# A change to a kernel

A Trainium2 kernel in raw Bass. Each change is traced through the code before it is run; then its result is given, and at the end why.

## The inputs

From the reference program:

~~~python
D_MODEL = 1024
BATCH = 1
SEQ = 256
DEPTH = 2
HEAD_DIM = 64
ATT_HEADS = D_MODEL // HEAD_DIM
ATT_WIDTH = ATT_HEADS * HEAD_DIM
ROT_DIM = HEAD_DIM // 4
ROPE_THETA = 500000.0
DILATED_PATTERNS = ((128, 1), (512, 4), (2048, 16))
MAX_REACH = 2048
Q_BLOCK = 128
SSM_WIDTH = D_MODEL // 2
SSM_GROUP = 16
SSM_GROUPS = SSM_WIDTH // SSM_GROUP
SSM_STATE = 64
POOL_WIDTH = 2 * D_MODEL
POOL_WINDOWS = (2, 4, 8, 16)
POOL_GROUP = POOL_WIDTH // len(POOL_WINDOWS)
EVEN_IN = 4 * ATT_WIDTH + 2 * SSM_WIDTH
EVEN_OUT = ATT_WIDTH + SSM_WIDTH
ODD_IN = 2 * POOL_WIDTH
N_EVEN = (DEPTH + 1) // 2
N_ODD = DEPTH // 2
RMS_EPS = 1e-6
RET_HEAD_DIM = 128
RET_WIDTH = D_MODEL // 2
RET_HEADS = RET_WIDTH // RET_HEAD_DIM
HGRN_HEAD_DIM = 128
HGRN_WIDTH = D_MODEL - RET_WIDTH
HGRN_HEADS = HGRN_WIDTH // HGRN_HEAD_DIM
MIX_WIDTH = RET_WIDTH + HGRN_WIDTH
IN_WIDTHS = [RET_WIDTH] * 4 + [HGRN_WIDTH] * 5
IN_COLS = sum(IN_WIDTHS)
RET_CHUNK = 128
HGRN_CHUNK = 64
ROPE_BASE = 10000.0
def setup_inputs(seed=0):
    out = dict(first_inputs(seed))
    for name, value in second_inputs(seed + 1).items():
        if name != "x":
            out[name + "_2"] = value
    return out
def setup_inputs(seed=0):
    import zlib
    import numpy as np
    out = dict(_drawn_inputs(seed))
    spreads = {}
    factors = {'ssm_a_re': 8.0,
     'ssm_glu_b': 5.917,
     'norm1_g_2': 2.822,
     'ret_norm_g_2': 6.363,
     'hgrn_norm_g_2': 6.573,
     'lower_bounds_2': 8.0,
     'norm2_g_2': 4.292,
     'final_norm_g_2': 2.832}
    for name, (base, spread) in spreads.items():
        noise = np.random.default_rng([zlib.crc32(name.encode()), seed]).standard_normal(out[name].shape)
        drawn = base * np.exp(spread * noise) if base else spread * noise
        out[name] = __import__('jax').numpy.asarray(drawn.astype(out[name].dtype))
    for name, factor in factors.items():
        out[name] = (out[name] * factor).astype(out[name].dtype)
    return out
~~~

## The kernel

This version passes the check below. Parts that the changes do not touch are left out, as marked.

~~~python
from contextlib import ExitStack
import math
import numpy as np
import concourse.bass as bass
from concourse import mybir
F32 = mybir.dt.float32
F32R = mybir.dt.float32r
U8 = mybir.dt.uint8
ALU = mybir.AluOpType
ACT = mybir.ActivationFunctionType
X = mybir.AxisListType.X
P = 128
S = 256
D = 1024
NT = S // P
DC = D // P
HEADS, HD = 16, 64
# ... lines 18 to 21 left out
SB = S // SL
# ... lines 23 to 26 left out
NE, CAP, FF = 16, 32, 1024
# ... lines 28 to 36 left out
VEC = {}
# ... lines 38 to 45 left out
CON = {}
# ... lines 47 to 58 left out
    mult = (d <= 128).astype(float) + ((d % 4 == 0) & (d <= 512)) + ((d % 16 == 0) & (d <= 2048))
# ... lines 60 to 97 left out
class Chain:
    def __init__(self, eng, sem):
        self.eng, self.sem, self.n = eng, sem, 0
    def go(self, ins):
        self.n += 1
        ins.then_inc(self.sem, 1)
    def settle(self):
        self.eng.wait_ge(self.sem, self.n)
    def link(self, ins):
        self.go(ins)
        self.settle()
def build(nc, a, out):
    with ExitStack() as ctx:
        def sb(name, shape, dt=F32):
            return ctx.enter_context(nc.sbuf_tensor(name, shape, dt))
        def sem(name):
            return ctx.enter_context(nc.semaphore(name))
        WORK = 17920
        shared = [("ring", [P, RING, SLOT]), ("xs", [P, NT, D]), ("xT", [P, DC, S]), ("work", [P, WORK])]
        with ExitStack() as names:
            ring, xs, xT, work = [names.enter_context(nc.sbuf_tensor(n, shape, F32)) for n, shape in shared]
        ring_r, xs_r, xT_r, work_r = [sb(n + "_parts", shape, F32R) for n, shape in shared]
        x = sb("x", [P, NT, D])
        row = sb("row", [P, D])
        vec = sb("vec", [P, NVEC])
        con = sb("con", [P, NCON])
        ssq = sb("ssq", [P, NT])
        std = sb("std", [P, NT])
        rstd = sb("rstd", [P, NT])
        DP = [ctx.enter_context(nc.psum_tensor(f"dense{i}", [P, 2, 512], F32)) for i in range(2)]
        WB = [ctx.enter_context(nc.psum_tensor(f"bank{i}", [P, 512], F32)) for i in range(4)]
        def vc(name, c=None):
            lo, hi = VEC[name]
            return vec[:, lo:hi] if c is None else vec[:, lo + c:lo + c + 1]
        def cn(name):
            lo, hi = CON[name]
# ... lines 134 to 170 left out
        eps = sb("eps", [P, 1])
# ... lines 172 to 176 left out
        scale = area(15872, "p (h i n) -> p h i n", h=2, i=NT, n=P)
# ... lines 178 to 202 left out
        x_lo2 = work_r[:, 4096:6144].rearrange("p (c i s) -> p c i s", c=DC, i=NT)
# ... lines 204 to 238 left out
        stat = sb("stat", [P, 8, 8])
# ... lines 240 to 271 left out
        unit_done = sem("unit_done")
# ... lines 273 to 301 left out
        def slot_of(u, parts=None):
            _, k, n = units[u]
            of = lambda mem, t, at=0: mem[:, ring_slot(t), at:at + k * n].rearrange("p (k n) -> p k n", k=k)
# ... lines 305 to 321 left out
        x_in = [sem(f"x_in{i}") for i in range(NT)]
        vec_in = sem("vec_in")
        bmat_in = sem("bmat_in")
        cmat_in = sem("cmat_in")
        pool_in = sem("pool_in")
        row_in = sem("row_in")
        act_own, dve_own, pool_own = sem("act_own"), sem("dve_own"), sem("pool_own")
# ... lines 329 to 335 stand in the diff
        eps_set = sem("eps_set")
        gated = sem("gated")
        pv_done = sem("pv_done")
        rope_done = sem("rope_done")
        frac_ready = sem("frac_ready")
        phi_ready = sem("phi_ready")
        bpow_ready = sem("bpow_ready")
# ... lines 343 to 373 left out
        out_sent = sem("out_sent")
# ... lines 375 to 418 left out
        final_done = sem("final_done")
# ... lines 420 to 424 left out
        def _(sp):
            sp.dma_start(vec[:], a["vectors"]).then_inc(vec_in, 16)
            for i in range(NT):
                sp.dma_start(x[:, i, :], a["x"][0][i * P:(i + 1) * P, :]).then_inc(x_in[i], 16)
            sp.dma_start(con[:], a["constants"]).then_inc(small_in, 16)
            def load(u):
                src, k, n = units[u]
                if free_at(place[u]):
                    sp.wait_ge(unit_done, free_at(place[u]))
                sp.dma_start(slot_of(u), src).then_inc(landed[slot_no[u]], 16)
            for u in range(FIRST2[0]):
                load(u)
            for l in range(2):
# ... lines 438 to 441 left out
                def load_moe(e, j, turn=None):
                    u = MOE[l] + j
                    s = slot_no[u]
                    if turn is not None:
                        sp.wait_ge(unit_done, turn * (6 * TURN_E) + (u - WHEEL + 1))
                    elif j >= WHEEL:
                        sp.wait_ge(unit_done, u - WHEEL + 1)
                    elif s >= RING:
                        sp.wait_ge(gm_sb, 4 * (l + 1))
                    else:
                        sp.wait_ge(unit_done, free_at(place[u]))
# ... lines 453 to 459 left out
                        dst = slot_mem(s).rearrange("p (q n) -> p q n", q=2)
                    sp.dma_start(dst, src).then_inc(landed[s], 16)
                for j in range(6 * TURN_E):
                    load_moe(j // 6, j)
                with sp.Fori(1, NE // TURN_E) as turn:
                    for j in range(6 * TURN_E):
# ... lines 466 to 474 stand in the diff
            g = nc.gpsimd
            gp.wait_ge(x_in[0], 16)
            gp.dma_start(b_rows, a["ssm_b"].rearrange("p (c f n) -> p c f n", c=4, f=2)).then_inc(bmat_in, 16)
            lo, hi = VEC["ssm_d"]
            for i in range(SL):
                gp.dma_start(skip[32 * i:32 * i + 32, :].rearrange("p (j c) -> p j c", j=4),
                             a["vectors"][:, lo:hi].rearrange("(j m) c -> m j c", j=4)).then_inc(skip_in, 16)
            gp.wait_ge(xt_ps, 4)
            gp.dma_start(cmat, a["ssm_c"].rearrange("p (f t m) -> p f t m", f=2, t=SSM_TILES)).then_inc(cmat_in, 16)
            for w, t in enumerate((q_tok, k_tok)):
                gp.wait_ge(dense_out, 3 + 2 * w)
                hv = t.rearrange("p i (h c) -> p i h c", c=HD)
                for i in range(NT):
                    x1, x2 = hv[:, i, :, 0:8], hv[:, i, :, 8:16]
                    cc = cn("rope_c").rearrange("p (i c) -> p i c", i=NT)[:, i:i + 1, :].to_broadcast([P, HEADS, 8])
                    ss = cn("rope_s").rearrange("p (i c) -> p i c", i=NT)[:, i:i + 1, :].to_broadcast([P, HEADS, 8])
# ... lines 491 to 495 left out
                    g.tensor_tensor(x1, t4[0], t4[1], ALU.subtract).then_inc(rope_done, 1)
                    g.tensor_tensor(x2, t4[2], t4[3], ALU.add).then_inc(rope_done, 1)
                    gp.wait_ge(rope_done, 4 * w + 2 * i + 2)
            def high_part(u):
                gp.wait_ge(landed[slot_no[u]], 16 * count_in[u])
                gp.wait_ge(unit_done, free_at(high_place[u]))
                g.tensor_copy(slot_of(u, True)[0], slot_of(u)).then_inc(pool_hi_done, 1)
            gp.wait_ge(ssm_done, 1)
            gp.dma_start(row[:], a["post_norm"][0:1, :].partition_broadcast(P)).then_inc(row_in, 16)
            own.link(g.tensor_copy(gs_hi, gsT))
            g.tensor_tensor(gs_lo, gsT, gs_hi.bitcast(F32), ALU.subtract).then_inc(gs_lo_done, 1)
# ... lines 507 to 510 left out
            gp.wait_ge(x_ready, 2)
            gp.dma_start(row[:], a["post_norm"][1:2, :].partition_broadcast(P)).then_inc(row_in, 16)
            gp.wait_ge(x_ready, 4)
            n_rot = 0
            for l in range(2):
                for w, t in enumerate((rq_tok, rk_tok)):
                    gp.wait_ge(dense_out, 26 + 11 * l + 7 + w)
                    hv = t.rearrange("p i (h c) -> p i h c", c=RD)
                    for i in range(NT):
# ... lines 520 to 527 left out
                        g.tensor_tensor(x1, t4[0], t4[1], ALU.subtract).then_inc(rot_done, 1)
                        g.tensor_tensor(x2, t4[2], t4[3], ALU.add).then_inc(rot_done, 1)
# ... lines 530 to 532 left out
                with gp.Fori(0, NE) as e:
                    gp.wait_ge(csel_sb, e + (NE * l + 1))
                    gp.wait_ge(gt_ps, e + ((NE + 1) * l + 1))
                    for i in range(NT):
                        g.tensor_tensor(wsel[:, i], csel[:, i:i + 1, :].to_broadcast([P, 4, CAP]),
                                        aff[:, i, bass.ds(e, 1)].unsqueeze(2).to_broadcast([P, 4, CAP]),
                                        ALU.mult).then_inc(wsel_sb, 1)
            gp.wait_ge(rot_done, n_rot)
            gp.dma_start(row[:], a["final_norm_g_2"].rearrange("(o n) -> o n", o=1).partition_broadcast(P)).then_inc(row_in, 16)
        @block.scalar
        def _(act):
            own = Chain(act, act_own)
            s = nc.scalar
            def load_sqrt():
                own.link(s.activation(warm[:], eps[:], ACT.Sqrt))
            def rms(i, src):
                own.link(s.activation(xs[:, i, :], src, ACT.Square, accum_out=ssq[:, i:i + 1]))
# ... lines 550 to 563 stand in the diff
            def t_out(u, dst, c0, func=ACT.Copy, d=None):
                act.wait_ge(unit_done, u + 1)
                s.activation(dst[:, c0:c0 + 4, :], DP[u % 2 if d is None else d][:].rearrange("p b (c s) -> p (b c) s", c=2),
                             func).then_inc(dense_out, 1)
            act.wait_ge(vec_in, 16)
            s.activation(small[:, 1, :], vc("log_dt"), ACT.Exp).then_inc(tiny, 1)
            act.wait_ge(tiny, 1)
# ... lines 571 to 573 left out
            for i in range(NT):
                act.wait_ge(x_in[i], 16)
                rms(i, x[:, i, :])
# ... lines 577 to 581 left out
            s.activation(small[:, 8:10, :], small[:, 8:10, :], ACT.Sin, scale=TURN).then_inc(tiny, 1)
# ... lines 583 to 585 left out
            for k in range(2):
                act.wait_ge(bmat_ps, 1)
                s.activation(bmat[:, 8 * k:8 * k + 8].rearrange("p t f m -> p (t f m)"), WB[k][:], ACT.Copy).then_inc(bmat_sb, 1)
            act.wait_ge(xT_ready, 4)
            s.activation(x0_hi, xT[:], ACT.Copy).then_inc(x_hi_done, 1)
            def sincos(c):
                act.wait_ge(frac_ready, 2)
                angle = cs[:, :, 4 * SB * c:4 * SB * (c + 1)]
                s.activation(angle, angle, ACT.Sin, scale=TURN).then_inc(cs_ready, 1)
            def blocks_in(j):
                act.wait_ge(u_ps, 1)
                s.activation(u_blocks.rearrange("p (c j) b -> p j c b", j=4)[:, j],
                             WB[j][:, 0:S].rearrange("p (c b) -> p c b", c=4), ACT.Copy).then_inc(u_sb, 1)
            def bpow_transposed(k):
                act.wait_ge(bt_ps, k + 1)
                both = bass.AP(tensor=cs.tensor, offset=B_AT + 2 * k * P, ap=[[WORK, P], [2048, 2], [P, 2], [1, P]])
                s.activation(both, WB[2 + k % 2][:].rearrange("p (f t n) -> p f t n", f=2, t=2), ACT.Copy).then_inc(bt_sb, 1)
# ... lines 603 to 606 left out
            def tokens_out(i):
                act.wait_ge(yt_ps, 1)
                s.activation(yg.rearrange("p c (b i) -> p i c b", i=SL)[:, i],
                             WB[i][:, 0:S].rearrange("p (c b) -> p c b", c=4), ACT.Copy).then_inc(yg_ready, 1)
            def exps(n):
                for h in (2 * n, 2 * n + 1):
                    act.wait_ge(sc_max, 2 * h + 2)
                    e = esc[:, h % 2]
                    s.activation(e[:, 0:1, :], e[:, 0:1, :], ACT.Exp, scale=-1.0, bias=nmax[:, h, 0:1],
                                 accum_out=esum[:, h, 0:1]).then_inc(sc_exp, 1)
                    s.activation(e[:, 1:3, :], e[:, 1:3, :], ACT.Exp, scale=-1.0, bias=nmax[:, h, 1:2],
                                 accum_out=esum[:, h, 1:2]).then_inc(sc_exp, 1)
            def high_part(u):
                act.wait_ge(landed[slot_no[u]], 16 * count_in[u])
                if high_place[u] > place[u] and free_at(high_place[u]):
                    act.wait_ge(unit_done, free_at(high_place[u]))
                s.activation(slot_of(u, True)[0], slot_of(u), ACT.Copy).then_inc(hi_done, 1)
            act.wait_ge(unit_done, 1)
            s.activation(u_steps, DP[0][:].rearrange("p z (c b i) -> p (z c) i b", c=2, i=SL), ACT.Copy).then_inc(dense_out, 1)
# ... lines 626 to 663 left out
            for c in range(4):
                s.activation(sg[:, c, :], DP[0][:, c // 2, (c % 2) * S:(c % 2 + 1) * S], ACT.Sigmoid,
                             bias=vc("glu_b", c)).then_inc(dense_out, 1)
# ... lines 667 to 698 left out
            s.activation(lbt[:, 2, :], lbt[:, 0, :], ACT.Sigmoid, scale=-1.0).then_inc(lb_sig, 1)
            for l in range(2):
# ... lines 701 to 706 left out
                for d in range(2):
                    high_part(u + 4 + d)
                    act.wait_ge(unit_done, u + d + 3)
                    z = DP[d][:].rearrange("p b (c s) -> p (b c) s", c=2)
                    s.activation(decays[:, 1 - d], z, ACT.Sigmoid).then_inc(dense_out, 1)
                    s.activation(k2[:, d], z, ACT.Sigmoid, scale=-1.0).then_inc(dense_out, 1)
                def mixed_keys(n):
                    half = 1 << (n - 1)
# ... lines 715 to 718 left out
                    s.activation(kmix[n % 2].rearrange("p (m r n) -> p m r n", r=2, n=half),
                                 bass.AP(tensor=q2.tensor, offset=K2_AT, ap=dims), ACT.Copy).then_inc(km_ready, 1)
# ... lines 721 to 734 left out
                for j in range(NT):
                    own.link(s.activation(rtmp[:], WB[2 + j][:], ACT.Square, scale=RD ** -0.5,
                                          accum_out=stat[:, 0, j:j + 1]))
                s.activation(stat[:, 1, 0:2], stat[:, 0, 0:2], ACT.Sqrt, scale=1.0 / 512, bias=eps[:]).then_inc(head_std, 1)
                tok_out(u + 6, rv_tok, 0, d=0)
                for w, t in enumerate((rqT, rkT)):
                    act.wait_ge(rt_ps, 2 * l + w + 1)
                    for b in range(2):
                        s.activation(t[:, 2 * b:2 * b + 2, :], WB[b][:].rearrange("p (c s) -> p c s", c=2),
                                     ACT.Copy).then_inc(rt_sb, 1)
# ... lines 745 to 749 left out
                for j in range(NT):
                    for h in range(RH):
                        own.link(s.activation(rtmp[:, 0:P], WB[2 + j][:, h * P:(h + 1) * P], ACT.Square,
                                              accum_out=stat[:, 2, 4 * j + h:4 * j + h + 1]))
                t_out(u + 8, rgT, 0, ACT.Silu, d=0)
                s.activation(stat[:, 3, :], stat[:, 2, :], ACT.Sqrt, scale=1.0 / RD, bias=eps[:]).then_inc(head_std, 1)
                load_sqrt()
                for i in range(NT):
                    act.wait_ge(x_ready, 5 + 6 * l + i)
# ... lines 759 to 761 left out
                for i in range(NT):
                    s.activation(affe[:, i, :], WB[0][:, NE * i:NE * i + NE], ACT.Exp, scale=rstd[:, i:i + 1],
                                 bias=stat[:, 5, i:i + 1], accum_out=stat[:, 6, i:i + 1]).then_inc(lg_exp, 1)
                with act.Fori(0, NE) as e:
                    act.wait_ge(unit_done, e * 6 + (MOE[l] + 4))
                    s.activation(sgate, WB[0][:, 0:256], ACT.Silu).then_inc(sg_sb, 1)
                    act.wait_ge(gt_ps, e + ((NE + 1) * l + 2))
                    s.activation(wselT, WB[1][:, 256:512].rearrange("p (i s) -> p i s", i=NT), ACT.Copy).then_inc(gt_sb, 1)
                    act.wait_ge(ht_ps, e + (NE * l + 1))
                    s.activation(hidT, WB[2][:, 0:256].rearrange("p (b c) -> p b c", b=2), ACT.Copy).then_inc(ht_sb, 1)
                load_sqrt()
                for i in range(NT):
                    act.wait_ge(x_ready, 6 + 6 * l + 2 * (i + 1))
                    rms(i, x[:, i, :])
        @block.vector
        def _(dve):
            own = Chain(dve, dve_own)
# ... lines 779 to 804 stand in the diff
            def norm_between(k, name):
# ... lines 806 to 816 stand in the diff
                return small[:, n, :]
            dve.wait_ge(vec_in, 16)
            dve.wait_ge(tiny, 2)
            own.link(tt(sm(3), vc("log_dt"), sm(2), ALU.subtract))
            own.link(stt(sm(3), sm(3), 1.0, sm(1), ALU.add, ALU.mult))
            tt(sm(4), vc("a_re"), sm(3), ALU.mult).then_inc(tiny_v, 1)
            own.link(tt(sm(7), vc("a_im"), sm(3), ALU.mult))
            own.link(ts(sm(10), sm(7), 1.0 / (2 * math.pi), None, ALU.mult))
            own.link(ts(sm(11), sm(10), ROUND, None, ALU.add))
            own.link(ts(sm(11), sm(11), -ROUND, None, ALU.add))
            own.link(stt(sm(12), sm(11), -6.28125, sm(7), ALU.mult, ALU.add))
            own.link(stt(sm(12), sm(11), -(2 * math.pi - 6.28125), sm(12), ALU.mult, ALU.add))
            ts(sm(0), sm(12), 1.0 / (2 * math.pi), None, ALU.mult).then_inc(phi_ready, 1)
            dve.wait_ge(phi_ready, 1)
            own.link(ts(sm(8), sm(0), 0.25, None, ALU.add))
            own.go(ts(sm(10), sm(8), ROUND, None, ALU.add))
            own.link(ts(sm(11), sm(0), ROUND, None, ALU.add))
            own.link(ts(small[:, 10:12, :], small[:, 10:12, :], -ROUND, None, ALU.add))
            own.link(tt(sm(8), sm(8), sm(10), ALU.subtract))
            tt(sm(9), sm(0), sm(11), ALU.subtract).then_inc(tiny_v, 1)
# ... lines 837 to 860 left out
            v.memset(stat[:, 7, 0:1], 0.0).then_inc(bpow_ready, 1)
# ... lines 862 to 886 left out
            v.memset(stat[:, 7, 0:1], 0.0).then_inc(cpow_ready, 1)
# ... lines 888 to 896 left out
            tt(cs[:, 1, :], cs[:, 1, :], nearest[1], ALU.subtract).then_inc(frac_ready, 1)
            own.settle()
            tt(cs[:, 0, :], cs[:, 0, :], nearest[0], ALU.subtract).then_inc(frac_ready, 1)
            dve.wait_ge(frac_ready, 2)
            tt(steps, sm(2).unsqueeze(2).to_broadcast([P, SSM_TILES, SB]),
               cn("not_first").unsqueeze(1).to_broadcast([P, SSM_TILES, SB]), ALU.mult).then_inc(dve_own, 1)
# ... lines 903 to 928 left out
            def low_part(u, quarter=None):
# ... lines 930 to 933 left out
                hi, lo = slot_of(u, True)
# ... lines 935 to 1021 left out
            for g, more in enumerate(((24, 25), (), (26,), ())):
# ... lines 1023 to 1026 left out
                for c in range(4):
                    ins = stt(gT[:, 4 * g + c, :], d[:, c // 2, (c % 2) * S:(c % 2 + 1) * S], vc("pscale", 4 * g + c),
# ... lines 1029 to 1037 left out
            for l in range(2):
# ... lines 1039 to 1056 left out
                def pick(n):
                    dve.wait_ge(lv_ps, 9 * l + n + 1)
                    for tl in range(NT):
                        src = WB[2 * (n % 2) + tl][:].rearrange("p (h t) -> p h t", h=RH)
                        if n == 0:
                            ins = v.tensor_copy(pairs[:, tl], src)
                        elif n == LEVELS:
                            ins = v.tensor_copy(cross[:, tl], src)
                        else:
                            m = masks[:, n:n + 1, :].to_broadcast([P, RH, P])
                            ins = v.copy_predicated(pairs[:, tl], m, src)
                        ins.then_inc(lv_sb, 1)
                view = lambda at, dims: bass.AP(tensor=q2.tensor, offset=at, ap=[[WORK, P]] + dims)
                def operands(n):
                    half = 1 << (n - 2)
# ... lines 1072 to 1116 left out
                def merge(k):
                    gain, gate = ((f"ret_{l}", rgT), (f"hgrn_{l}", hgT))[k]
                    for b in range(2):
# ... lines 1120 to 1126 left out
                        tt(m_lo[:, both, :], mT[:, both, :], m_hi[:, both, :].bitcast(F32), ALU.subtract).then_inc(gm_sb, 1)
                dve.wait_ge(dense_out, DO + 10)
# ... lines 1129 to 1132 left out
                for j in range(NT):
                    tt(mix[:, j, 0:512].rearrange("p (h n) -> p h n", h=RH), WB[2 + j][:].rearrange("p (h n) -> p h n", h=RH),
                       stat[:, 3, 4 * j:4 * j + 4].unsqueeze(2).to_broadcast([P, RH, P]), ALU.mult).then_inc(mix_tok, 1)
                dve.wait_ge(dense_out, DO + 11)
                merge(0)
                for i in range(NT):
                    if i == 0:
                        dve.wait_ge(tile0_ps, 3 + l)
                    else:
                        dve.wait_ge(unit_done, MOE[l])
                    tt(x[:, i, :], x[:, i, :], DP[i][:].rearrange("p b n -> p (b n)"), ALU.add).then_inc(x_ready, 1)
# ... lines 1144 to 1149 left out
                stt(stat[:, 5, 0:2], stat[:, 4, 0:2], -1.0, rstd[:], ALU.mult, ALU.mult).then_inc(lg_max, 1)
                dve.wait_ge(lg_exp, 2 * (l + 1))
                own.link(v.reciprocal(stat[:, 6, 2:4], stat[:, 6, 0:2]))
                tt(aff, affe, stat[:, 6, 2:4].unsqueeze(2).to_broadcast([P, NT, NE]), ALU.mult).then_inc(aff_sb, 1)
# ... lines 1154 to 1175 left out
                def expert_out(e):
                    dve.wait_ge(unit_done, e * 6 + (MOE[l] + 6))
                    v.tensor_copy(ye, WB[3][:, 0:256]).then_inc(ye_sb, 1)
                def choose(e, first=False):
                    if not first:
                        dve.wait_ge(wsel_sb, e * 2 + 2 * NE * l)
                    tt(csel, slot[:, :, bass.ds(e, 1)].to_broadcast([P, NT, CAP]),
                       cn("slots").unsqueeze(1).to_broadcast([P, NT, CAP]), ALU.is_equal).then_inc(csel_sb, 1)
# ... lines 1184 to 1196 left out
                expert_out(NE - 2)
                expert_input(NE - 1)
                hidden(NE - 1)
                expert_out(NE - 1)
                dve.wait_ge(sc_y, NE * (l + 1))
                for i in range(NT):
                    for b in range(2):
# ... lines 1204 to 1215 stand in the diff
                stt(xs[:, i, :], x[:, i, :], rstd[:, i:i + 1], row[:], ALU.mult, ALU.mult).then_inc(final_done, 1)
        @block.tensor
        def _(pe):
            mm, tr = nc.tensor.matmul, nc.tensor.transpose
            def arrived(u):
                if u in SPLIT:
# ... lines 1222 to 1232 left out
            def token_unit(u, act_T, d, slots=()):
# ... lines 1234 to 1245 left out
                last.then_inc(unit_done, 1)
            def t_unit(u, act_T, d, slots=()):
# ... lines 1248 to 1261 left out
                last.then_inc(unit_done, 1)
            def rows_unit(u, act_T, first, last_unit, slots=()):
                w = slot_of(u, u in SPLIT)
                arrived(u)
                for i in range(NT):
                    for n in range(2):
                        ahead(slots, 2 * i + n)
                        for k in range(4):
                            if u in SPLIT:
                                last = products(DP[i][:, n, :], [t[k][:, i * P:(i + 1) * P] for t in act_T],
                                                [t[:, k, 512 * n:512 * n + 512] for t in w], first and k == 0,
                                                last_unit and k == 3)
# ... lines 1274 to 1289 stand in the diff
                    last.then_inc(xt_ps, 1)
            def tile_in_xT():
                count["xT"] += 2
                pe.wait_ge(xT_ready, count["xT"])
            pe.wait_ge(small_in, 16)
            for i in range(NT):
                transpose_x(i)
            tile_in_xT()
            tile_in_xT()
# ... lines 1299 to 1306 left out
            def blocks(_):
                pe.wait_ge(dense_out, 1)
# ... lines 1309 to 1352 left out
            def outputs(c):
# ... lines 1354 to 1359 left out
                for t in tiles_of(c):
                    o, at = WB[2 + c % 2][:, SB * (t % 4):SB * (t % 4) + SB], SB * (t % 4)
# ... lines 1362 to 1399 left out
            def turned(n):
# ... lines 1401 to 1409 left out
            def values(n):
                pe.wait_ge(et_sb, 2 * n + 2)
                for i, j, k, start, stop in ((0, 0, 0, True, True), (1, 0, 1, True, False), (1, 1, 2, False, True)):
                    for h in range(2):
                        r, at = slice(64 * h, 64 * h + 64), (2 * n + h) * HD
# ... lines 1415 to 1420 left out
            def at(step, n):
                return lambda: step(n)
# ... lines 1423 to 1425 left out
            for m in range(1, 11):
                if m > 1:
                    pe.wait_ge(dense_out, read_out[m - 2])
# ... lines 1429 to 1442 left out
            pe.wait_ge(dense_out, 14)
# ... lines 1444 to 1452 left out
            def pooled(g):
                pe.wait_ge(dense_out, 16 + g + 1)
# ... lines 1455 to 1465 left out
            for g in range(4):
                if g >= 2:
                    pe.wait_ge(dense_out, 16 + g - 1)
                if g == 1:
                    pe.wait_ge(dense_out, 16)
                token_unit(14 + g, (xT_r, x_lo), DP[g % 2], [[], [at(pooled, g - 1)], [], []] if g else
                           [[], [at(transpose_x, 1)], [tile_in_xT], []])
            for g in range(4):
                pe.wait_ge(dense_out, 16 + 4 + g - 1)
                t_unit(18 + g, (xT_r, x_lo), DP[g % 2], [[], [at(pooled, 3)], [], []] if g == 0 else ())
            for g in range(4):
                if g < 2:
                    pe.wait_ge(dense_out, 16 + 8 - 1 + g)
# ... lines 1479 to 1481 left out
                c = slice(4 * g, 4 * g + 4)
                t_unit(22 + g, (mix_hi[:, c, :], mix_lo[:, c, :].rearrange("p c (i s) -> p c i s", i=NT)), DP[g % 2])
            pe.wait_ge(gated, 12)
            for n in range(4):
                pe.wait_ge(g_lo_done, n + 1)
                rows_unit(26 + n, [[t[:, 4 * n + c, :] for c in range(4)] for t in (g_hi, g_lo)], n == 0, n == 3,
# ... lines 1488 to 1497 stand in the diff
                        pe.wait_ge(km_ready, (LEVELS - 1) * l + n)
                    if n >= 2:
                        pe.wait_ge(lv_sb, 18 * l + 2 * (n - 1))
                    for tl in range(NT):
                        for h in range(RH):
                            o = WB[2 * (n % 2) + tl][:, h * P:(h + 1) * P]
# ... lines 1504 to 1509 left out
                            else:
                                half = 1 << (n - 1)
# ... lines 1512 to 1543 left out
                def ret_out(h):
                    if h == 0:
                        pe.wait_ge(mix_tok, 4 * l + 2)
                        pe.wait_ge(dense_out, DO + 9)
# ... lines 1548 to 1561 left out
                                          mix[:, i, ch * P:(ch + 1) * P], ident)
                        last.then_inc(gm_ps, 1)
                read_out = (1, 2, 4, 6, 7, 8, 9, 10, 11)
                ahead_of = {4: [[], [], [at(level, 0)], [at(level, 1)]],
                            5: [[at(level, 2)], [at(level, 3)], [at(level, 4)], [at(level, 5)]],
                            6: [[at(level, 6)], [at(level, 7)], [at(level, 8)], [hgrn_out]],
# ... lines 1568 to 1577 stand in the diff
                        token_unit(u + n, xs[:].rearrange("p i (c s) -> p c i s", c=DC), DP[n % 2], ahead_of.get(n, ()))
                        continue
                    (token_unit if n in (0, 4, 5, 6) else t_unit)(u + n, (xT_r, x_lo2), DP[n % 2], ahead_of.get(n, ()))
                pe.wait_ge(dense_out, DO + 11)
                for n in range(2):
                    pe.wait_ge(gm_sb, 4 * l + 2 * (n + 1))
                    chunks = range(4 - 4 * n, 8 - 4 * n)
                    rows_unit(OUT2[l] + n, [[t[:, c, :] for c in chunks] for t in (m_hi, m_lo)], n == 0, n == 1,
                              [[], [], [at(mix_transposes, 0)], []] if n == 0 else ())
                pe.wait_ge(router_in, 32)
                for i in range(NT):
                    pe.wait_ge(x_ready, 5 + 6 * l + i)
                    transpose_rows(x, i)
                    tile_in_xT()
                    for k in range(DC):
                        last = mm(WB[0][:, NE * i:NE * i + NE], xT[:, k, i * P:(i + 1) * P], wr[:, l, k, :], start=k == 0,
                                  stop=k == DC - 1)
# ... lines 1595 to 1599 left out
                pe.wait_ge(zero_set, l + 2)
                yb = [DP[r // 2][:, r % 2, :] for r in range(4)]
                for r in range(4):
                    last = mm(yb[r], zeros, xT[:, 0:2, :].rearrange("p c s -> p (c s)"), start=True, stop=True)
                    if r >= 2:
                        last.then_inc((ge_ps, gt_ps)[r - 2], 1)
                pe.wait_ge(slot_sb, l + 1)
# ... lines 1607 to 1613 stand in the diff
                    pe.wait_ge(csel_sb, e + (NE * l + 1))
                    for i in range(NT):
                        for q in range(4):
                            last = mm(WB[3][32 * q:32 * q + 32, 256:512].rearrange("p (b m) -> p b m", b=2), csel[:, i, :],
                                      xs[:, i, :].rearrange("p (m q b) -> p q b m", q=4, b=2)[:, q], start=i == 0,
                                      stop=i == 1, skip_group_check=True)
                    last.then_inc(ge_ps, 1)
# ... lines 1621 to 1625 left out
                def expert(e, j0, turn=None, more=True):
                    one = e + (NE * l + 1)
                    def in_place(j):
                        s = slot_no[MOE[l] + j0 + j]
                        had = 16 * count_in[MOE[l] + j0 + j]
                        pe.wait_ge(landed[s], had if turn is None else turn * (16 * (6 * TURN_E // WHEEL)) + had)
                        return slot_mem(s)
                    pe.wait_ge(xe_sb, one)
                    for j in range(4):
# ... lines 1635 to 1640 left out
                        last.then_inc(unit_done, 1)
# ... lines 1642 to 1654 left out
                    for j in range(2):
                        w = in_place(4 + j)
                        for qq in range(2):
                            for b in range(2):
                                q = 2 * j + qq
                                for r in range(4):
                                    at = qq * 2 * FF + b * FF + 256 * r
# ... lines 1662 to 1664 left out
                        last.then_inc(unit_done, 1)
# ... lines 1666 to 1669 left out
                    for i in range(NT):
                        for r in range(4):
                            rows = slice(32 * r, 32 * r + 32)
# ... lines 1673 to 1726 left out
~~~

## The check

Each version is built for the chip and then run in the instruction-level simulator with its race detector on. The run must end, and the outputs must be finite and agree with the reference within bounds. A version can fail by a data race, a semaphore race, a deadlock, NaN or inf, wrong values, a read of memory that it has not written, or a refusal by the build. The simulator fills memory that was never written with NaN and refuses most reads of bytes that still belong to an earlier tile.

## Change 1, to the kernel above

~~~diff
--- before.py
+++ after.py
@@ -329,7 +329,11 @@
         x_ready = sem("x_ready")
         std_ready = sem("std_ready")
         tile0_ps = sem("tile0_ps")
+        half_ps = sem("half_ps")
         xs_ready = sem("xs_ready")
+        sum_half = sem("sum_half")
+        gain_hi = sem("gain_hi")
+        full_ready = sem("full_ready")
         xt_ps = sem("xt_ps")
         xT_ready = sem("xT_ready")
         dense_out = sem("dense_out")
@@ -466,9 +470,10 @@
                         load_moe(turn * TURN_E + j // 6, j, turn)
                 for j in range(6 * TURN_E * (NE // TURN_E), 6 * NE):
                     load_moe(j // 6, j)
-            sp.wait_ge(final_done, NT)
-            sp.dma_start(out.rearrange("(i p) n -> p i n", p=P), xs[:]).then_inc(out_sent, 16)
-            sp.wait_ge(out_sent, 16)
+            for i in range(NT):
+                sp.wait_ge(final_done, i + 1)
+                sp.dma_start(out[i * P:(i + 1) * P, :], xs[:, i, :]).then_inc(out_sent, 16)
+            sp.wait_ge(out_sent, 16 * NT)
         @block.gpsimd
         def _(gp):
             own = Chain(gp, pool_own)
@@ -550,14 +555,29 @@
                 s.activation(std[:, i:i + 1], ssq[:, i:i + 1], ACT.Sqrt, scale=1.0 / D, bias=eps[:]).then_inc(std_ready, 1)
             def norm_between(last, k):
                 load_sqrt()
-                for i in range(NT):
-                    if i == 0:
-                        act.wait_ge(tile0_ps, k)
-                    else:
-                        act.wait_ge(unit_done, last + 1)
-                    rms(i, DP[i][:].rearrange("p a b -> p (a b)"))
-                    act.wait_ge(x_ready, 2 * (k - 1) + i + 1)
-                    rms(i, x[:, i, :])
+                at = 2 * (k - 1)
+                dense_rms = lambda i: rms_halves(i, DP[i], (half_ps, at + i + 1), (tile0_ps, k) if i == 0 else (unit_done, last + 1))
+                sum_rms = lambda i: rms_halves(i, x[:, i, :].rearrange("p (b n) -> p b n", b=2), (sum_half, at + i + 1),
+                                               (x_ready, at + i + 1))
+                dense_rms(0)
+                sum_rms(0)
+                dense_rms(1)
+                gain_high(0, ("pre1", "n1_0")[k - 1], 4 * k, 8 * at)
+                sum_rms(1)
+                gain_high(1, ("pre1", "n1_0")[k - 1], 4 * k, 8 * at)
+            def rms_halves(i, of, first, second):
+                act.wait_ge(*first)
+                own.link(s.activation(xs[:, i, 0:512], of[:, 0, :], ACT.Square, accum_out=stat[:, 7, 0:1]))
+                own.go(s.activation(stat[:, 7, 1:2], stat[:, 7, 0:1], ACT.Identity, scale=1.0 / D, bias=eps[:]))
+                act.wait_ge(*second)
+                own.link(s.activation(xs[:, i, 512:1024], of[:, 1, :], ACT.Square, accum_out=ssq[:, i:i + 1]))
+                s.activation(std[:, i:i + 1], ssq[:, i:i + 1], ACT.Sqrt, scale=1.0 / D, bias=stat[:, 7, 1:2]).then_inc(std_ready, 1)
+            def gain_high(i, name, turned, done):
+                for c in range(DC):
+                    if c % 4 == 0:
+                        act.wait_ge(xt_ps, turned + 2 * i + c // 4 + 1)
+                    s.activation(xT_r[:, c, i * P:(i + 1) * P], WB[2 * i + c // 4][:, (c % 4) * P:(c % 4 + 1) * P], ACT.Identity,
+                                 scale=vc(name, c)).then_inc(gain_hi, 1)
             def tok_out(u, dst, lo, scale=1.0, d=None):
                 act.wait_ge(unit_done, u + 1)
                 s.activation(dst[:, :, lo:lo + 512], DP[u % 2 if d is None else d][:], ACT.Copy, scale=scale).then_inc(dense_out, 1)
@@ -779,26 +799,28 @@
             v = nc.vector
             tt, ts, stt = v.tensor_tensor, v.tensor_scalar, v.scalar_tensor_tensor
             v.memset(eps[:], EPS).then_inc(eps_set, 1)
-            count = {"std": 0, "xt": 0}
+            count = {"std": 0, "xt": 0, "hi": 0}
             def inverse(i):
                 count["std"] += 1
                 dve.wait_ge(std_ready, count["std"])
                 own.link(v.reciprocal(rstd[:, i:i + 1], std[:, i:i + 1]))
             def normalise(i):
                 inverse(i)
-                ts(xs[:, i, :], x[:, i, :], rstd[:, i:i + 1], None, ALU.mult).then_inc(xs_ready, 1)
+                for b in range(2):
+                    half = slice(512 * b, 512 * b + 512)
+                    ts(xs[:, i, half], x[:, i, half], rstd[:, i:i + 1], None, ALU.mult).then_inc(xs_ready, 1)
             def gain_out(i, name, low=None):
                 for half in range(2):
                     count["xt"] += 1
                     dve.wait_ge(xt_ps, count["xt"])
                     g = vc(name)[:, 4 * half:4 * half + 4].unsqueeze(2).to_broadcast([P, 4, P])
                     if low is not None:
-                        c = slice(4 * half, 4 * half + 4)
-                        full = xs[:].rearrange("p i (c s) -> p c i s", c=DC)[:, c, i, :]
-                        hi = xT_r[:, c, i * P:(i + 1) * P]
-                        own.link(tt(full, WB[2 * i + half][:].rearrange("p (c s) -> p c s", c=4), g, ALU.mult))
-                        own.link(v.tensor_copy(hi, full))
-                        tt(low[:, c, i, :], full, hi.bitcast(F32), ALU.subtract).then_inc(xT_ready, 1)
+                        for c in range(4 * half, 4 * half + 4):
+                            count["hi"] += 1
+                            dve.wait_ge(gain_hi, count["hi"])
+                            ins = stt(low[:, c, i, :], WB[2 * i + half][:, (c % 4) * P:(c % 4 + 1) * P], vc(name, c),
+                                      xT_r[:, c, i * P:(i + 1) * P].bitcast(F32), ALU.mult, ALU.subtract)
+                        ins.then_inc(xT_ready, 1)
                         continue
                     tt(xT[:, 4 * half:4 * half + 4, i * P:(i + 1) * P],
                        WB[2 * i + half][:].rearrange("p (c s) -> p c s", c=4), g, ALU.mult).then_inc(xT_ready, 1)
@@ -806,11 +828,17 @@
                 dve.wait_ge(row_in, 16 * k)
                 for i in range(NT):
                     inverse(i)
-                    stt(xs[:, i, :], DP[i][:].rearrange("p b n -> p (b n)"), rstd[:, i:i + 1], row[:], ALU.mult,
-                        ALU.mult).then_inc(dense_out, 1)
-                    dve.wait_ge(dense_out, {1: 14, 2: 24}[k] + i + 1)
-                    tt(x[:, i, :], x[:, i, :], xs[:, i, :], ALU.add).then_inc(x_ready, 1)
+                    for b in range(2):
+                        half = slice(512 * b, 512 * b + 512)
+                        ins = stt(xs[:, i, half], DP[i][:, b, :], rstd[:, i:i + 1], row[:, half], ALU.mult, ALU.mult)
+                        if b:
+                            ins.then_inc(dense_out, 1)
+                            dve.wait_ge(dense_out, {1: 14, 2: 24}[k] + i + 1)
+                        else:
+                            own.link(ins)
+                        tt(x[:, i, half], x[:, i, half], xs[:, i, half], ALU.add).then_inc((sum_half, x_ready)[b], 1)
                     dve.wait_ge(x_ready, 2 * (k - 1) + i + 1)
+                    dve.wait_ge(sum_half, 2 * (k - 1) + i + 1)
                     normalise(i)
                     gain_out(i, name, x_lo if k == 1 else x_lo2)
             def sm(n):
@@ -1204,12 +1232,26 @@
                         tt(x[:, i, 512 * b:512 * b + 512].rearrange("p (r n) -> p r n", r=2),
                            x[:, i, 512 * b:512 * b + 512].rearrange("p (r n) -> p r n", r=2),
                            DP[b][:, :, 256 * i:256 * i + 256], ALU.add).then_inc(x_ready, 1)
-                dve.wait_ge(x_ready, 10 + 6 * l)
                 if l == 0:
+                    rows_of = lambda c, i: xs[:].rearrange("p i (c s) -> p c i s", c=DC)[:, c, i, :]
                     for i in range(NT):
+                        dve.wait_ge(x_ready, 8 + 2 * i)
                         normalise(i)
+                        for half in range(2):
+                            count["xt"] += 1
+                            dve.wait_ge(xt_ps, count["xt"])
+                            c = slice(4 * half, 4 * half + 4)
+                            tt(rows_of(c, i), WB[2 * i + half][:].rearrange("p (c s) -> p c s", c=4),
+                               vc("n1_1")[:, c].unsqueeze(2).to_broadcast([P, 4, P]), ALU.mult).then_inc(full_ready, 1)
+                    dve.wait_ge(full_ready, 4)
                     for i in range(NT):
-                        gain_out(i, "n1_1", x_lo2)
+                        for half in range(2):
+                            c = slice(4 * half, 4 * half + 4)
+                            hi = xT_r[:, c, i * P:(i + 1) * P]
+                            own.link(v.tensor_copy(hi, rows_of(c, i)))
+                            tt(x_lo2[:, c, i, :], rows_of(c, i), hi.bitcast(F32), ALU.subtract).then_inc(xT_ready, 1)
+                else:
+                    dve.wait_ge(x_ready, 16)
             dve.wait_ge(row_in, 48)
             for i in range(NT):
                 inverse(i)
@@ -1274,16 +1316,19 @@
                                 continue
                             last = mm(DP[i][:, n, :], act_T[k][:, i * P:(i + 1) * P], w[:, k, 512 * n:512 * n + 512],
                                       start=first and k == 0, stop=last_unit and k == 3)
+                        if last_unit and n == 0:
+                            last.then_inc(half_ps, 1)
                     if i == 0 and last_unit:
                         last.then_inc(tile0_ps, 1)
                 last.then_inc(unit_done, 1)
-            count = {"xs": 0, "xT": 0}
+            count = {"xs": 0, "xT": 0, "full": 0}
             def transpose_x(i):
-                count["xs"] += 1
-                pe.wait_ge(xs_ready, count["xs"])
                 transpose_rows(xs, i)
             def transpose_rows(rows, i):
                 for half in range(2):
+                    if rows is xs:
+                        count["xs"] += 1
+                        pe.wait_ge(xs_ready, count["xs"])
                     for c in range(4):
                         last = tr(WB[2 * i + half][:, c * P:(c + 1) * P],
                                   rows[:, i, (4 * half + c) * P:(4 * half + c + 1) * P], ident)
@@ -1488,10 +1533,11 @@
                           [[], [], [lambda: pe.wait_ge(gated, 16)], []] if n == 0 else ())
             for l in range(2):
                 u, DO = FIRST2[l], 26 + 11 * l
+                def full_rows():
+                    count["full"] += 2
+                    pe.wait_ge(full_ready, count["full"])
                 transpose_x(0)
-                if l == 1:
-                    transpose_x(1)
-                tile_in_xT()
+                (full_rows if l else tile_in_xT)()
                 def level(n):
                     pe.wait_ge(lv_ready, LV * l + (2 * n + 1 if n >= 2 else 3))
                     if 1 <= n < LEVELS:
@@ -1568,10 +1614,13 @@
                             7: [[at(ret_transposes, 0)], [at(ret_transposes, 1)], [at(ret_scores, 0)], [at(ret_scores, 1)]],
                             8: [[at(ret_out, 0), at(ret_scores, 2)], [at(ret_out, 1), at(ret_scores, 3)],
                                 [at(ret_out, 2)], [at(ret_out, 3), at(mix_transposes, 1)]]}
-                ahead_of[0] = [[], [] if l else [at(transpose_x, 1)], [tile_in_xT], []]
+                ahead_of[0] = [[], [at(transpose_x, 1)], [full_rows if l else tile_in_xT], []]
                 for n in range(9):
                     if n == 1 and l == 0:
                         pe.wait_ge(dense_out, DO)
+                    if n == 1 and l == 1:
+                        tile_in_xT()
+                        tile_in_xT()
                     if n >= 2:
                         pe.wait_ge(dense_out, DO + read_out[n - 2])
                     if u + n in WHOLE:
@@ -1607,7 +1656,7 @@
                 for i in range(NT):
                     last = tr(WB[2][:, NE * i:NE * i + NE], rankT[:, i * P:(i + 1) * P], ident[0:NE, 0:NE])
                 last.then_inc(slot_ps, 1)
-                count["xs"] += NT
+                count["xs"] += 2 * NT
                 def gather(e):
                     if isinstance(e, int) and e == 0:
                         pe.wait_ge(xs_ready, count["xs"])
~~~

### Trace

1. Hunks in order.
 - Semaphores `half_ps`, `sum_half`, `gain_hi`, `full_ready` are added.
 - The output DMA is split per tile, with `out_sent` awaited at 32.
 - ACT `norm_between` works on 512-column halves through `rms_halves`, using `stat[:, 7, 0:2]`. The new `gain_high` writes `xT_r` from `WB`.
 - DVE `normalise` increments `xs_ready` twice. The low branch of `gain_out` becomes one `stt` per chunk. The norm sum goes by halves, with `sum_half`.
 - The end of layer 0 on DVE writes gained rows into `xs` (`full_ready`), then makes hi and lo.
 - PE increments `half_ps`, waits on `xs_ready` per half, and waits on `full_ready` at l=1. `count["xs"]` grows by `2 * NT`.

2. Output. DMA 0 waits for `final_done` 1 and reads `xs[:, 0, :]`. Meanwhile DVE and ACT write only `xs[:, 1, :]`. The two increments share `out_sent`, but the only wait is 32, the full total, so no intermediate value is used. Clean.

3. `half_ps`. `last.then_inc(half_ps, 1)` sits after the `k` loop, at n=0 of a last unit, so once for each i. The k=1 norm sees 1, 2 and the k=2 norm 3, 4. ACT waits for `at + i + 1` with `at` 0 and 2, the same values. The later `OUT2` increments have no waiter. This follows `tile0_ps`, which DVE waits for at `3 + l`. ACT reads `DP[i][:, 0, :]` while PE writes `DP[i][:, 1, :]`. A `[P, 2, 512]` F32 tensor puts these in different 2 KiB banks, so they do not collide.

4. `rms_halves` arithmetic. Square, linked, gives the half sum. Identity gives sum/D + eps into `stat[:, 7, 1:2]`. The second link settles `act_own` for both, so Sqrt reads a finished bias and `ssq`, and the result is sqrt((a+b)/D + eps).
 Could the next Identity overwrite the bias while the earlier Sqrt reads it? A linked Square lies between them on ACT, whose queue is strict FIFO, so its awaited completion follows the Sqrt. DVE's printed memsets of `stat[:, 7, 0:1]` belong to the SSM phase, upstream of the first last unit.

5. `xs` scratch, k=1, i=0. DVE's first `stt` follows `std_ready`, hence ACT's scratch writes. The b=0 `tt` reads `xs[:, 0, 0:512]` and increments `sum_half` to 1. Only then does ACT square into those columns. The upper half waits for `x_ready` 1, after the b=1 `tt`. `normalise(0)` waits for the second `std_ready`. ACT posts std in the order dense 0, sum 0, dense 1, sum 1, and DVE consumes it in that order. `std[0]` and `ssq[0]` are rewritten only after `sum_half`, hence after DVE's reciprocal.

6. `xs_ready`. Initial, k=1 and k=2 tiles give 4 each, 12 in all. PE adds one per half and reaches 12. The MoE then adds 4. Whether hidden DVE lines there use `normalise` is not shown. The doubled `2 * NT` fits if they do. The `rows is xs` test leaves the router's `transpose_rows(x, i)` without a wait.

7. `gain_high` counts. `xt_ps` stands at 4 before k=1, so the waits are 5, 6 for tile 0 and 7, 8 for tile 1. For k=2 the base is 8. DVE's `count["hi"]` goes from 1 to 16, then to 32, matching 8 ACT increments per tile.
 The ACT write to `xT_r` follows the PE transposes, which are queued after every old `xT` matmul. `xT_ready` is posted after DVE has seen `gain_hi`, so PE's `tile_in_xT` covers both parts. The `stt` has one PSUM tensor, one SBUF tensor and a pointer scalar, which is legal. ACT Identity with a `[P, 1]` scale into F32R rounds as the old copy did.

8. Can ACT deadlock in `gain_high(1)`? It waits for the tile 1 transpose, which sits in a slot inside unit 14, after `arrived(14)`. If that unit is split and ACT made its high part only after the norm, there would be a cycle. DVE's old `gain_out(1)` already waited for the same transpose inside its unbroken `norm_between`, so DVE's `low_part(14)` had to come earlier. A low part needs the high part, and the norm already made ACT and DVE alternate. ACT's high part therefore had to precede the norm. The same argument covers k=2. `gain_high(0)` needs only the transpose before the unit, and `dense_rms(1)` needs `unit_done` from before it. No cycle shows.

9. PSUM banks in `gain_high`. ACT posts `gain_hi` for chunk c and goes on to chunk c+1 of `WB[2 * i + c // 4]`, while DVE's `stt` reads chunk c of that bank. These are two reads of one bank and quadrant by different engines, unordered for neighbouring chunks. The Trainium skill's PSUM page says such read pairs raise `PSUM_COLLISION` on silicon. As a memory race it has no writer: PE refills the bank only after `xT_ready`. Whether the simulator flags two reads is not shown. This stays open as the main risk.

10. End of layer 0. `x_ready` is 6 after the output sums, then the four adds run i outer: 8 after tile 0, 10 after tile 1. The waits `8 + 2 * i` match, and l=1 waits for 16. For each half, DVE waits for `xt_ps` and overwrites only the half of `xs` just transposed. PE waits for `full_ready` 2, transposes tile 1 in slot 1, and waits for 4 in slot 2. DVE reaches `normalise(1)` without needing more from PE than the first transpose.

11. First unit of l=1. It must read `xs`, since `xT_r` is finished only at the two `tile_in_xT` calls before n=1. The membership of `WHOLE` is left out. A layer 0 unit in it would now read rows without gain, because k=2 no longer fills `xs`. The printed lines neither show nor exclude that. DVE's later hi and lo steps only read `xs`, as PE does, and write `xT_r` and `x_lo2` before PE is released.

12. The sum scratch, counts and waits close. The riskiest new access is DVE's `stt` read of `WB` beside ACT's read of the next chunk. Its data are ordered by `dve.wait_ge(gain_hi, count["hi"])`, and no write overlaps it. If the check treats read pairs as a bank conflict, B would come first. The hidden `WHOLE` list is the second doubt. The forecast is a pass, with moderate confidence.

Verdict before the run: it passes the check (chance of passing: 66 in 100).

### Result

The version failed with a data race.

~~~text
PsumBankConflict: PSUM bank conflict (core 0): DVE READ(bank0) and the earlier Activation READ(bank0) both use PSUM bank 4, partitions 0-31, and nothing orders them: the earlier instruction is Activation instruction #121 and engine DVE is only synchronized with Activation instructions through #118.
Prior Instruction I-923 : ACT Activation out=[dt.float32r@xT_parts_set+768:[[2048, 128], [1, 128]]] in=[dt.float32@bank0_set+384:[[512, 128], [1, 128]], 0, dt.float32@vec_set+11:[[160, 128], [1, 1]], 0] func=ActivationFunctionType.Identity  update:S[gain_hi]++1
Current Instruction I-1837 : DVE TensorScalarPtr wait:S[gain_hi]>=1 out=[dt.float32r@xs_parts_set:[[2048, 128], [1, 128]]] in=[dt.float32@bank0_set:[[512, 128], [1, 128]], dt.float32@vec_set+8:[[160, 128], [1, 1]], dt.float32@xT_parts_set:[[2048, 128], [1, 128]]] op0=AluOpType.mult reverse0=False op1=AluOpType.subtract reverse1=False apply_transpose=False is_tensor_scalar_addr=False is_scalar_tensor_tensor=True is_tensor_tensor_scan=False negate_second_output=False 
~~~

## Trying a fix

Step 9 found this: DVE I-1837, released at `gain_hi` 1 (Activation #118), reads chunk 0 of `bank0`; unordered I-923 (#121) reads chunk 3 there. The repair waits once per `half` for all four increments, covering both tiles and both norms through the shared `gain_out`.

~~~diff
--- before.py
+++ after.py
@@ -816,7 +816,7 @@
                     g = vc(name)[:, 4 * half:4 * half + 4].unsqueeze(2).to_broadcast([P, 4, P])
                     if low is not None:
+                        count["hi"] += 4
+                        dve.wait_ge(gain_hi, count["hi"])
                         for c in range(4 * half, 4 * half + 4):
-                            count["hi"] += 1
-                            dve.wait_ge(gain_hi, count["hi"])
                             ins = stt(low[:, c, i, :], WB[2 * i + half][:, (c % 4) * P:(c % 4 + 1) * P], vc(name, c),
                                       xT_r[:, c, i * P:(i + 1) * P].bitcast(F32), ALU.mult, ALU.subtract)
~~~

DVE now enters a bank only after the fourth ACT read of it; ACT then moves to another bank, and PE refills only after `xT_ready`. The waits become 4, 8, 12, 16 and then up to 32, matching eight increments per tile. ACT needs only `xt_ps` for each half, so no cycle is added. The remaining risk is a fault later in the change, chiefly the hidden `WHOLE` list and the new end of layer 0. Chance of passing: 82 in 100.

The patched version passed the check.

The run confirms that one wait per `half` clears the reported conflict and that no other fault stops the check; the patched version was not run on a chip. The patch cures the fault: DVE enters a bank after all four ACT reads of it. It gives up the chunk-by-chunk overlap of ACT and DVE inside a bank. ACT's next half may still overlap, and the rest of the change stands.

## Why change 1 failed

The deciding rule is on the Trainium skill's PSUM page: two engines may not be on one bank and 32-partition quadrant at once, reads against reads included, even at disjoint columns.

Before the change, DVE alone read `WB` in the low branch of `gain_out`. It made `full` in `xs`, and took both the high and the low part from there.

A chip would be harmed if the reads overlap: the page measured ScalarE-read with VectorE-read raising `PSUM_COLLISION` on trn2, with readers mostly getting wrong data. This kernel on a chip: not run.

The trace in hindsight. Step 9 found the right pair, "two reads of one bank and quadrant by different engines, unordered for neighbouring chunks", and cited the page saying that such pairs collide. It then weakened this with "As a memory race it has no writer" and left open whether the simulator flags two reads. The page it cited counts them as collisions, so the code already held a fault, whatever the check did.

Step 12 repeated the slip: `dve.wait_ge(gain_hi, count["hi"])` orders the data of one chunk in `xT_r`, not the use of the bank. With `count["hi"]` at 1, three more ACT reads of `WB[0]` may still be to come, and no printed wait holds DVE's first read of the bank until `gain_hi` reaches 4.

Step 3 did apply the bank rule to `DP`, so the same test was at hand. The semaphore counts in steps 7 and 10 recount correctly. The second doubt of step 12, the left-out `WHOLE` list, did not show as a fault when the patched version passed.

To carry over. When a change splits a PSUM tile's readers between ScalarE and VectorE with a semaphore per chunk, check that no access by one engine can run at the same time as an access by the other to the same bank and 32-partition quadrant. Two reads collide as well, and ordering the data of one chunk does not order the accesses to the bank's other chunks.
